# A change to a kernel

A Trainium2 kernel in Tile. Each change is traced through the code before it is run; then its result is given, and at the end why.

## The inputs

From the reference program:

~~~python
D_MODEL = 1024
BATCH = 1
SEQ = 512
DEPTH = 1
HEAD_DIM = 64
NSA_HEADS = D_MODEL // (2 * HEAD_DIM)
NSA_KV_GROUPS = max(1, NSA_HEADS // 4)
NSA_HPG = NSA_HEADS // NSA_KV_GROUPS
NSA_CMP_LEN = 32
NSA_CMP_STRIDE = 16
NSA_CMP_HID = 128
NSA_SEL_BLOCK = 64
NSA_SEL_TOP = 16
NSA_WINDOW = 512
NSA_Q_CHUNK = 64
MOBA_HEADS = D_MODEL // (2 * HEAD_DIM)
MOBA_BLOCK = 256
MOBA_TOP = 3
MOBA_Q_CHUNK = 32
N_EXPERTS = 32
TOP_K = 4
D_FF = 1024
SWIGLU_LIMIT = 7.0
SWIGLU_ALPHA = 1.702
MOE_BLOCK = 128
EPS = 1e-6
NEG = -1e30
FORCE_SCORE = 1e4
NSA_W = NSA_HEADS * HEAD_DIM
NSA_KV_W = NSA_KV_GROUPS * HEAD_DIM
MOBA_W = MOBA_HEADS * HEAD_DIM
MIX_W = NSA_W + MOBA_W
IN_WIDTHS = (NSA_W, NSA_KV_W, NSA_KV_W, NSA_KV_W, NSA_KV_W, NSA_KV_W, NSA_KV_W,
             3 * NSA_HEADS, MOBA_W, MOBA_W, MOBA_W)
IN_W = sum(IN_WIDTHS)
_gather_blocks = jax.vmap(jax.vmap(lambda blocks, idx: blocks[idx]))
CONV_C = 1024
CONV_W = 31
FOX_HEADS = 16
FOX_HD = 64
Q_BLOCK = 128
def setup_inputs(seed=0):
    out = dict(first_inputs(seed))
    for name, value in second_inputs(seed + 1).items():
        if name != "x":
            out[name + "_2"] = value
    return out
def setup_inputs(seed=0):
    import zlib
    import numpy as np
    out = dict(_drawn_inputs(seed))
    spreads = {}
    factors = {'ln1_g': 7.255,
     'ln2_g': 2.974,
     'nsa_q_gain': 8.0,
     'nsa_k_gain': 8.0,
     'moba_q_gain': 8.0,
     'moba_k_gain': 8.0,
     'router_b': 3.07,
     'exp_b1': 7.301,
     'exp_b2': 34.404,
     'norm1_g_2': 3.031,
     'conv_ln_g_2': 19.917,
     'conv_ln_b_2': 21.136,
     'normf_g_2': 8.233,
     'conv_b_2': 8.0,
     'norm2_g_2': 7.295}
    for name, (base, spread) in spreads.items():
        noise = np.random.default_rng([zlib.crc32(name.encode()), seed]).standard_normal(out[name].shape)
        drawn = base * np.exp(spread * noise) if base else spread * noise
        out[name] = jnp.asarray(drawn.astype(out[name].dtype))
    for name, factor in factors.items():
        out[name] = (out[name] * factor).astype(out[name].dtype)
    return out
~~~

## The kernel

This version passes the check below. Parts that the changes do not touch are left out, as marked.

~~~python
import itertools
import math
from contextlib import ExitStack
import numpy as np
import concourse.bacc as bacc
import concourse.bass as bass
import concourse.tile as tile
from concourse import mybir
from concourse.bass_utils import run_bass_kernel_spmd
F = mybir.dt.float32
FR = mybir.dt.float32r
BF = mybir.dt.bfloat16
# ... lines 13 to 15 left out
OP = mybir.AluOpType
AX = mybir.AxisListType
PSUM = bass.MemoryType.PSUM
NEG = -1e30
S, D = 512, 1024
TB, KC = 4, 8
# ... lines 22 to 33 left out
class Model:
    def __init__(self, tc, A, out):
        self.tc, self.nc, self.A, self.out = tc, tc.nc, A, out
# ... lines 37 to 39 left out
    def pool(self, name, bufs=1, side=None, space=None):
        kw = {}
        if side:
            kw["side"] = side
        if space is not None:
            kw["space"] = space
        p = self.tc.alloc_tile_pool(name=name, bufs=bufs, **kw)
        self.open.append(p)
        return p
    def close(self, *pools):
        for p in pools:
            p.release()
            self.open.remove(p)
# ... lines 53 to 56 left out
    def setup(self):
        nc, A = self.nc, self.A
        self.cst = c = self.pool("cst")
        self.per = self.pool("per")
        tc = self.tc
        self.x1_d = tc.dram_tile([S, D], F, name="x1_d")
        self.x_d = tc.dram_tile([S + CAP, D], F, name="x_d")
# ... lines 64 to 66 left out
        for tb in range(TB):
# ... lines 68 to 89 left out
    def x_tiles(self):
        self.xp = [self.per.tile([128, 2 * D], F, name="xt", bufs=2).rearrange("p (t d) -> p t d", t=2)
                   for _ in range(2)]
        self.xt = [self.xp[tb // 2][:, tb % 2] for tb in range(TB)]
# ... lines 94 to 96 left out
    def col(self, name, n=8):
        o = COLS[name]
        return self.colv[:, o:o + n]
    def split(self, hi, lo, src, hi_eng="a"):
        nc = self.nc
        if hi_eng == "a":
            nc.scalar.activation(hi, src, AF.Copy)
        else:
            nc.vector.tensor_copy(hi, src)
        nc.vector.tensor_tensor(lo, src, hi.bitcast(F), op=OP.subtract)
# ... lines 107 to 109 left out
        nc.tensor.matmul(ps, lh, rh, start=start, stop=False)
        nc.tensor.matmul(ps, lh, rl, start=False, stop=False)
        nc.tensor.matmul(ps, ll, rh, start=False, stop=stop)
    def transpose_in(self, psp, src, tb, hT, tag="tr", bufs=None):
        nc = self.nc
        for kq in range(2):
            ps = psp.tile([128, 4, 128], F, name="tr", tag=tag, bufs=bufs)
            for k in range(4):
                kk = kq * 4 + k
                nc.tensor.transpose(ps[:, k], src[:, kk * 128:(kk + 1) * 128], self.ident)
            hi, lo = (t[:, kq * 4:kq * 4 + 4, tb * 128:(tb + 1) * 128] for t in hT)
# ... lines 121 to 128 left out
    def rms_rows(self, pool, src, junk, n=TB):
        nc = self.nc
        ss = pool.tile([128, n], F, name="ss", bufs=2)
        for tb in range(n):
# ... lines 133 to 140 left out
        nc.scalar.activation(rs, ss, AF.Ln, bias=self.eps, scale=1.0 / D)
        nc.scalar.activation(rs, rs, AF.Exp, scale=-0.5)
# ... lines 143 to 148 left out
    def stream(self, pool, chunks, bufs=3, ahead=2, three=False):
        nc = self.nc
        raw, spl = {}, {}
        chunks = list(chunks)
# ... lines 153 to 155 left out
                raw[i] = pool.tile([128, KC, n], F, name="sraw", bufs=bufs)[:, :, :chunks[i].shape[2]]
                nc.sync.dma_start(raw[i], chunks[i])
        def split(i):
            if i < len(chunks):
                r = raw.pop(i)
                spl[i] = tuple(pool.tile([128, KC, n], FR, name=f"s{x}", bufs=ahead + 1)[:, :, :r.shape[2]]
                               for x in "hl")
                nc.scalar.activation(spl[i][0], r, AF.Copy)
                (self.low or nc.vector).tensor_tensor(spl[i][1], r, spl[i][0].bitcast(F), op=OP.subtract)
                load(i + bufs)
        for i in range(bufs):
            load(i)
        yield
        for i in range(ahead):
            split(i)
        yield
        if three:
            split(2)
            yield [spl.pop(i) for i in range(3)]
            for i in range(3, 3 + ahead):
                split(i)
            yield
        for i in range(3 if three else 0, len(chunks)):
            split(i + ahead)
            yield spl.pop(i)
    def zT(self, ps, w, hT):
        for k in range(KC):
            self.mm3(ps, [t[:, k] for t in w], [t[k] for t in hT], k == 0, k == KC - 1)
# ... lines 184 to 190 stand in the diff
            for tb in range(TB):
                nc.tensor.transpose(p2[:, tb * 128:tb * 128 + 128], t[:, tb * 128:tb * 128 + 128], self.ident)
            nc.scalar.activation(dst, p2.rearrange("p (t c) -> p t c", t=TB), AF.Copy)
# ... lines 194 to 201 stand in the diff
        def rest():
            p2 = mm()
            nc.tensor.matmul(p2[:, :n], self.blk, sq[:, :n], start=True, stop=True)
            rr = pool.tile([128, 512], F, name="rr", bufs=bufs)
            nc.scalar.activation(rr[:, :n], p2[:, :n], AF.Ln, bias=self.eps, scale=1.0 / 64)
            nc.scalar.activation(rr[:, :n], rr[:, :n], AF.Exp, scale=-0.5)
            t, r = sq[:, :n], rr[:, :n]
            nc.scalar.activation(t, r, AF.Square, scale=0.125)
# ... lines 210 to 215 stand in the diff
        for f in later:
            f()
    def ada_load(self, pool, g, a, bufs):
        t = pool.tile([128, 512], F, name="adaw", bufs=bufs)
        self.nc.sync.dma_start(t, self.A["ada_w"][a * 128:a * 128 + 128, g * 512:(g + 1) * 512])
        return t
    def ada_step(self, acc, src, k):
        nc, sil = self.nc, self.sil[:, k:k + 1]
        if k == 0:
            nc.vector.tensor_scalar(acc, src, sil, None, op0=OP.mult)
        else:
            nc.vector.scalar_tensor_tensor(acc, src, sil, acc, op0=OP.mult, op1=OP.add)
    def ada_sums(self, pool, gs, done, lag=4):
        nc = self.nc
        parts = [(g, a) for g in gs for a in range(KC)]
# ... lines 231 to 234 left out
        def step(i):
# ... lines 236 to 246 left out
            if k == lag - 1 and i > lag:
                done(g - 1, st.pop(g - 1))
        def last():
            done(gs[-1], st.pop(gs[-1]))
        for i in range(2):
            load(i)
        return [lambda i=i: step(i) for i in range(len(parts))] + [lambda: None] * lag + [last]
    def block1(self):
        nc, A = self.nc, self.A
        self.ws = self.pool("ws1")
# ... lines 257 to 272 stand in the diff
        def banks(*names):
            it = itertools.cycle(names)
            def take():
                n = next(it)
                return psa.tile([128, 512], F, name=n, bufs=2 if n == "ot" else 1)
            return take
        mm, tile, small = banks("mm", "ot"), banks("acc", "pt0", "pt1"), banks("sc0", "sc1")
# ... lines 280 to 286 left out
        cT = self.col("c")
# ... lines 288 to 330 left out
        for tb in range(TB):
# ... lines 332 to 339 left out
        for tb in range(TB):
            for kq in range(2):
                ps = tile().rearrange("p (k n) -> p k n", k=4)
                for k in range(4):
                    kk = kq * 4 + k
# ... lines 345 to 380 left out
            for i in range(2):
                part(i, k)
# ... lines 383 to 388 stand in the diff
            ps = tile()
            self.zT(ps, next(w1), hT)
            return ps
        iq = pb.tile([128, TB, 32], I32, name="iq")
        nc.gpsimd.iota(iq, pattern=[[128, TB], [-16, 32]], base=0, channel_multiplier=1)
        dc, ok, neg = (pb.tile([128, TB, 32], F, name=n) for n in ("dc", "ok", "neg"))
# ... lines 395 to 397 left out
        nc.vector.tensor_scalar(dc, dc, 15.5, None, op0=OP.subtract)
        ea = self.pool("ea", side="right")
        cw2 = ea.tile([128, 2, 64], F, name="cw2")
        nc.sync.dma_start(cw2, A["nsa_cmp_w2"].rearrange("v p m -> p v m"))
        hid = ea.tile([128, 2, 2, 32], F, name="hid")
# ... lines 403 to 406 left out
        def compress(v):
            ps = tile_T()
            kvp = ea.tile([128, 16, 2, 32], F, name="kvp", bufs=2)
            for g in range(2):
                nc.vector.tensor_copy(kvp[:, :, g, 31], self.col("pos", 32)[:, v * 16:v * 16 + 16])
                z = ps[64 * g:64 * g + 64].rearrange("p (n l o) -> p o l n", l=8, o=2)
                for o in range(2):
                    for a in range(2):
                        dst, src = kvp[64 * o:64 * o + 64, 8 * a:8 * a + 8, g, :31], z[:, o, :, a:a + 31]
                        if o == g:
                            nc.scalar.activation(dst, src, AF.Copy)
                        else:
                            nc.vector.tensor_copy(dst, src)
            def rest():
                p2 = small()[:, :64].rearrange("p (g n) -> p g n", g=2)
                for l in range(16):
                    nc.tensor.matmul(p2, cw1[v][:, l], kvp[:, l], start=l == 0, stop=l == 15)
                u = ea.tile([128, 2, 32], F, name="gu", bufs=2)
                b = ea.tile([128, 1], F, name="gb", bufs=2)
                nc.vector.tensor_copy(b, p2[:, 0, 31:32])
                nc.scalar.activation(u, p2, AF.Identity, bias=b)
                self.gelu(ea, hid[:, v], u, [128, 2, 32])
            self.later.append(rest)
        def compressed():
# ... lines 431 to 437 stand in the diff
            nc.vector.tensor_copy(vcc, p2)
        def gates(pool):
            ps = tile_T()
            t = pool.tile([32, S], F, name="gT")
            nc.scalar.activation(t, ps[:32], AF.Copy)
            def turn():
                p2 = mm()
                for tb in range(TB):
                    nc.tensor.transpose(p2[:, tb * 32:tb * 32 + 32], t[:, tb * 128:tb * 128 + 128],
                                        self.ident[:32, :32])
                nc.scalar.activation(gat, p2[:, :128].rearrange("p (t c) -> p t c", t=TB)[:, :, :24], AF.Copy)
                self.sigmoid(gat, gat)
            self.later.append(turn)
        compress(0)
# ... lines 452 to 459 stand in the diff
        self.close(ea)
        pm = self.pm = self.pool("pm", side="right")
        self.g2 = pm.tile([128, D], F, name="g2")
        at = self.pool("at1", side="right")
        mm = banks("mm")
        def work():
            take = banks("acc", "ot")
            for i in range(-2, 15):
# ... lines 468 to 471 left out
                for k in range(KC):
                    self.mm3(ps, [t[:, k] for t in w], [t[k] for t in hT], k == 0, k == KC - 1)
                    if k < KC - 1:
                        yield
                if i < 0:
# ... lines 477 to 489 stand in the diff
        bias, pcT, turns = {}, {}, {}
        half = lambda i: slice(64 * i, 64 * i + 64)
# ... lines 492 to 508 stand in the diff
                nc.vector.tensor_tensor(w[:, i], ps, cb, op=OP.add)
            m = at.tile([128, 2, TB, 1], F, name="cm", bufs=2)
            full = [128, 2, TB, 32]
            nc.vector.tensor_reduce(m, w, axis=AX.X, op=OP.max)
            nc.vector.tensor_tensor(w, w, m.to_broadcast(full), op=OP.subtract)
            nc.scalar.activation(w, w, AF.Exp)
            nc.vector.tensor_reduce(m, w, axis=AX.X, op=OP.add)
            nc.vector.reciprocal(m, m)
            for i in range(2):
                nc.vector.tensor_tensor(m[:, i, :, 0], m[:, i, :, 0], gv[:, :, i, j, 0], op=OP.mult)
                nc.vector.tensor_tensor(w[:, i], w[:, i], ok, op=OP.mult)
            nc.vector.tensor_tensor(w, w, m.to_broadcast(full), op=OP.mult)
            w2 = at.tile([128, TB, 2, 32], F, name="cw2")
            nc.vector.tensor_copy(w2, w.rearrange("p i t n -> p t i n"))
            def turn():
                p2 = psa.tile([64, S], F, name="pt0")
                for qb in range(TB):
                    nc.tensor.transpose(p2[:, qb * 128:qb * 128 + 128], w2[:, qb].rearrange("p i n -> p (i n)"),
                                        self.ident)
                pcT[j] = at.tile([64, S], F, name="pcT", bufs=2)
                nc.scalar.activation(pcT[j], p2, AF.Copy)
            turns[j] = turn
# ... lines 531 to 538 stand in the diff
            return f
        units = []
        def add(q, k, v, j, **kw):
            for qb in range(TB):
                qs = slice(qb * 128, qb * 128 + 128)
# ... lines 544 to 550 stand in the diff
                        o=lambda i, key=kw["key"], qs=qs: ots[key][half(i), qs],
                        start=not kw["gated"], stop=br == len(k) - 1))
                    if kw["gated"] and br == 0:
                        def pre(j=j, qs=qs, key=kw["key"]):
                            for i in range(2):
                                r = slice(32 * i, 32 * i + 32)
                                nc.tensor.matmul(ots[key][half(i), qs], vcc[r], pcT[j][r, qs], start=True, stop=False,
                                                 tile_position=(32 * i, 64 * i))
                        units[-1]["pre"] = pre
            first = units[-TB * len(k)]
            first["begin"] = kw["begin"]
            if kw["gated"]:
                units[2 - TB * len(k)]["begin"] = lambda: turns[j]()
            first_pre = first.get("pre")
            def open_o(key=kw["key"], first_pre=first_pre):
                self.flush()
                ots[key] = psa.tile([128, S], F, name="ot", bufs=2)
                if first_pre:
# ... lines 569 to 579 stand in the diff
            abr[g] = at.tile([1, 512], F, name="abr")
            nc.scalar.dma_start(abr[g], A["ada_b"][:, 512 * g:512 * g + 512])
        def done(g, acc):
            if g == 9:
                bias_row(10)
            def f():
                ps = mm()
                if g < 10:
                    column(ps[:, :4], acc, self.one[:, :1])
                    columns(ps[:, :4], g)
                else:
                    cs = slice(512 * g - 5120, 512 * g - 4608)
                    nc.tensor.matmul(ps, self.one, acc, start=True, stop=False)
                    nc.tensor.matmul(ps, self.one[:1], abr[g], start=False, stop=True)
                    nc.scalar.activation(self.g2[:, cs], ps, AF.Copy)
                    if g == 10:
# ... lines 596 to 607 stand in the diff
            del todo[:m]
            if self.later:
                self.later.pop(0)()
# ... lines 611 to 615 left out
        for _ in W:
            pass
        self.flush()
        self.raw, self.xg = {}, {}
# ... lines 620 to 626 stand in the diff
        self.moe_start()
        psm = self.pool("psm1b", space=PSUM)
        mm = lambda: psm.tile([128, 512], F, name="mm", bufs=2)
        pso = self.pool("pso", space=PSUM)
        rw, rwa = (o1.tile([128, KC, 32], F, name=n) for n in ("rw", "rwa"))
        nc.scalar.dma_start(rw, A["router_w"].rearrange("(k p) n -> p k n", p=128))
        self.rb = pm.tile([128, 32], F, name="rb")
        nc.scalar.dma_start(self.rb, bcast_rows(A["router_b"], 32))
# ... lines 635 to 638 left out
        nc.vector.scalar_tensor_tensor(aff[:, 8:], mcol[:, 32:40], 1.0, self.col("ln2_g"), op0=OP.add, op1=OP.mult)
# ... lines 640 to 646 left out
        for j in range(8):
# ... lines 648 to 657 left out
            def turn(j=j, x1=x1, cols=cols):
                pl = pso.tile([128, TB, 32], F, name="pl")
                p2 = pso.tile([128, TB, 128], F, name="yt", bufs=2)
# ... lines 661 to 664 left out
                if j == 0:
                    nc.vector.tensor_copy(self.lg, pl)
                    pb = pso.tile([128, 32], F, name="pb")
# ... lines 668 to 686 left out
    def router(self):
        nc, A, c = self.nc, self.A, self.pm
# ... lines 689 to 721 left out
        for tb in range(TB):
            nc.vector.scalar_tensor_tensor(lg[:, tb], lg[:, tb], rs[:, tb:tb + 1], self.rb, op0=OP.mult, op1=OP.add)
        for tb in range(TB):
            nc.vector.max(mx[:, tb], lg[:, tb])
        for tb in range(TB):
# ... lines 727 to 733 left out
        ot = rt.tile([128, TB, 4, 2, 32], BF, name="ot")
        for tb in range(TB):
# ... lines 736 to 744 left out
        for tb in range(TB):
# ... lines 746 to 748 left out
        for tb in range(TB):
# ... lines 750 to 754 left out
        at = rt.tile([128, TB, 4, 128], BF, name="at")
        big = [128, 4, 128]
        pi = psr.tile([128, 2, 32], F, name="pi")
        for tb in range(TB):
# ... lines 759 to 763 left out
        for tb in range(TB):
# ... lines 765 to 782 left out
    def gates(self, psm, tok, cf, place, mx, oh, at, rank, io):
# ... lines 784 to 812 left out
        for tb in range(TB):
# ... lines 814 to 834 left out
        self.close(rt)
    def attend(self, units, pool, psp, scb=2, awb=2):
        nc = self.nc
        N = len(units)
        st = [None] * N
        def scores(u):
            if "begin" in u:
                u["begin"]()
            n = 128 * (u["qb"] + 1)
            s = dict(n=n, ps=[])
# ... lines 845 to 851 stand in the diff
            return s
        def soft(u, s):
# ... lines 854 to 856 left out
            for i in range(2):
                w = pool.tile([128, 512], F, name=f"aw{i}", bufs=awb)
                m = pool.tile([128, 1], F, name=f"am{i}", bufs=2)
                nc.vector.tensor_tensor_reduce(w[:, :n], s["ps"][i][:, :n], u["bias"](i), -1.0, 3e38,
                                               OP.add, OP.min, m)
                p = pool.tile([128, 512], F, name=f"ap{i}", bufs=3)
                nc.scalar.activation(p[:, :n], w[:, :n], AF.Exp, scale=-1.0, bias=m,
# ... lines 864 to 913 left out
    def moe_start(self):
        nc, A = self.nc, self.A
# ... lines 916 to 925 left out
        tiles = {}
# ... lines 927 to 954 left out
                self.raw[i] = self.per.tile([128, 2 * D], F, name="xt", bufs=2)
# ... lines 956 to 964 left out
    def moe_split(self, i, eng=None):
        nc = self.nc
        if i < 32 * 24:
            t, h = divmod(i, 2)
            src = self.raw[t][:, h * D:h * D + D]
            hi, lo = (self.ms.tile([128, D], FR, name=f"e{n}", bufs=5) for n in ("hi", "lo"))
# ... lines 971 to 977 left out
    def moe(self):
        nc, A = self.nc, self.A
# ... lines 980 to 993 left out
            return tuple(mo.tile([128, KC, 128], FR, name=f"xgT{i}", bufs=2) for i in "hl")
# ... lines 995 to 1015 left out
            sg = mo.tile([128, 512], F, name="sg", bufs=1)
# ... lines 1017 to 1026 left out
            hi, lo = (mo.tile([128, 4, 128], FR, name=f"gT{i}") for i in "hl")
# ... lines 1028 to 1118 left out
                        hi, lo = (mo.tile([128, 512], FR, name=f"gT{i}") for i in "hl") if n else \
                            (self.ms.tile([128, D], FR, name=f"e{i}", bufs=5)[:, :512] for i in ("hi", "lo"))
# ... lines 1121 to 1133 left out
        for tb in range(TB):
# ... lines 1135 to 1144 left out
    def overflow(self):
        nc, A, tc = self.nc, self.A, self.tc
        with tc.If(self.most > CAP):
# ... lines 1148 to 1150 left out
            for tb in range(TB):
# ... lines 1152 to 1154 left out
                for kq in range(2):
                    ps = pso.tile([128, 4, 128], F, name="otr")
                    for k in range(4):
                        kk = kq * 4 + k
# ... lines 1159 to 1168 left out
    def overflow_expert(self, ov, pso, hT, e):
        nc, A = self.nc, self.A
# ... lines 1171 to 1181 left out
        for tb in range(TB):
# ... lines 1183 to 1219 left out
    def norm_T(self, pool, psp, ss, gain, hT, tag="mm", bufs=None, first=None, each=None):
# ... lines 1221 to 1223 left out
        for tb in range(TB):
# ... lines 1225 to 1229 left out
        for k in range(KC):
# ... lines 1231 to 1236 left out
            hi, lo = (t[k] for t in hT)
# ... lines 1238 to 1254 left out
    def block2(self):
        nc, A = self.nc, self.A
        self.ws = self.pool("ws", side="right")
        self.w2 = self.stream(self.ws, (A["w2"][i * 128:(i + 1) * 128].rearrange("p (k n) -> p k n", k=KC)
# ... lines 1259 to 1265 stand in the diff
        nc.vector.memset(one, 1.0 / D)
        cp = b2.tile([96, S], BF, name="cpart")
        R = b2.tile([96, S], BF, name="R")
# ... lines 1269 to 1271 left out
        mm = lambda: psm.tile([128, 512], F, name="mm", bufs=3)
# ... lines 1273 to 1275 left out
        self.norm_T(nt, psn, ss, self.col("n1g"), hT, first=lambda: next(self.w2),
                    each=self.along(mm(), hT, self.w2))
        self.close(psn, nt)
        at = self.pool("at2", side="right")
        psa = self.pool("psa2", space=PSUM)
        fm = self.col("foxmask", 34)
# ... lines 1282 to 1285 left out
        def tile_T(src=hT):
            ps = mm()
            self.zT(ps, next(self.w2), src)
            return ps
        def forget():
# ... lines 1291 to 1296 left out
            nc.scalar.activation(lf[1], lf[1], AF.Ln, bias=1.0)
            nc.vector.scalar_tensor_tensor(lf[0], lf[0], 0.0, lf[1], op0=OP.min, op1=OP.subtract)
            nc.vector.memset(lf[1], 0.0)
            nc.vector.tensor_tensor_scan(lf[2], lf[0], lf[1], 0.0, OP.add, OP.add)
            bt = conv[3].bitcast(BF)[:96, :S]
            c = lf[2][:96]
            nc.vector.tensor_copy(cp, c)
            for i in (1, 2):
                nc.vector.tensor_tensor(c, c, cp if i == 1 else bt, op=OP.subtract)
                nc.vector.tensor_copy(bt, c)
                nc.vector.tensor_copy(cp[32 * i:32 * i + 32], bt[32 * i:32 * i + 32])
            nc.vector.tensor_scalar(R, cp, fm[:96, 0:1], fm[:96, 1:2], op0=OP.mult, op1=OP.add)
        def value(j):
# ... lines 1310 to 1319 stand in the diff
            nc.vector.tensor_scalar(o, z[:, :S], taps[:, 31 * j:31 * j + 1], self.col("conv_b")[:, j:j + 1],
                                    op0=OP.mult, op1=OP.add)
# ... lines 1322 to 1325 left out
            if j == 1:
                todo.append(lambda: nc.gpsimd.tensor_tensor(total, conv[0], o, op=OP.add))
# ... lines 1328 to 1333 left out
        def gate(dst):
            nc.scalar.activation(dst, tile_T(), AF.Tanh, scale=0.5)
        sgb = []
        def work():
# ... lines 1338 to 1346 stand in the diff
                yield
                yield
            for j in range(8):
                gate(v[j])
                yield
            for j in range(8):
                gate(sgb[j])
                yield
        L = [None] * 8
        def make(j):
            L[j] = at.tile([96, 2, S], BF, name="L", bufs=2)
            for i in range(2):
                h = 2 * j + i
                nc.vector.tensor_scalar(L[j][:, i], cp, fm[:96, 2 + 2 * h:3 + 2 * h], fm[:96, 3 + 2 * h:4 + 2 * h],
                                        op0=OP.mult, op1=OP.add)
        def evac(j, ot):
            def f():
                q[j], k[j] = again("q", j), again("k", j)
                nc.scalar.activation(q[j], ot, AF.Copy)
                nc.vector.tensor_tensor(k[j], ot, q[j].bitcast(F), op=OP.subtract)
            return f
        units = []
        half = lambda i: slice(64 * i, 64 * i + 64)
        for j in range(8):
# ... lines 1371 to 1385 stand in the diff
        W = work()
        for _ in range(4):
# ... lines 1388 to 1394 stand in the diff
        self.flush()
        self.low = None
        while todo:
            background(6)
        self.close(psa, at)
# ... lines 1400 to 1404 left out
        cv = list(conv)
        ps = psl.tile([128, S], F, name="lsum", bufs=2)
        next(W)
        nc.tensor.matmul(ps, one, total, start=True, stop=True)
# ... lines 1409 to 1412 left out
        ps = psl.tile([128, S], F, name="lsum", bufs=2)
# ... lines 1414 to 1429 left out
        def norm(j):
            u = cv[j]
            nc.vector.tensor_tensor(u, u, lf[1], op=OP.mult)
            nc.scalar.activation(u, u, AF.Identity, scale=self.col("conv_ln_g")[:, j:j + 1],
                                 bias=self.col("conv_ln_b")[:, j:j + 1])
            sg = silu[j] = pl.tile([128, S], F, name="sg", bufs=6)
            nc.scalar.activation(sg, u, AF.Tanh, scale=0.5)
            nc.vector.scalar_tensor_tensor(sg, sg, 1.0, u, op0=OP.add, op1=OP.mult)
        def split(j):
            sg = silu[j]
            conv[j] = again("conv", j)
            nc.scalar.activation(hT[0][j], sg, AF.Copy, scale=0.5)
            nc.vector.scalar_tensor_tensor(conv[j], sg, 0.5, hT[0][j].bitcast(F), op0=OP.mult, op1=OP.subtract)
        silu = {}
        ahead = 0
        for _ in W:
# ... lines 1446 to 1465 left out
        for j in range(8):
# ... lines 1467 to 1469 left out
            def turn(j=j, t=t):
                p2 = psl.tile([128, TB, 128], F, name="lsum", bufs=2)
# ... lines 1472 to 1498 left out
        self.psa = self.pool("psa6", space=PSUM)
        self.uraw, self.usp, self.act = {}, {}, {}
        self.done = 0
# ... lines 1502 to 1507 left out
    def split_u(self, i, eng):
        if i < 128:
            r = self.uraw.pop(i)
            hi = self.du.tile([128, KC, 128], FR, name="uh", bufs=2)
            lo = self.du.tile([128, KC, 128], FR, name="ul", bufs=2)
# ... lines 1513 to 1522 left out
        hi, lo = self.usp.pop(i)
        ps = self.psa.tile([128, 384], F, name="a", bufs=2)
# ... lines 1525 to 1533 left out
        nc, A = self.nc, self.A
        self.peer_start()
        psp = self.pool("ps4", bufs=2, space=PSUM)
        mm = lambda: psp.tile([128, 512], F, name="mm")
# ... lines 1538 to 1542 left out
                         each=self.along(psp.tile([128, 512], F, name="mm"), hT, self.w2))
# ... lines 1544 to 1552 left out
        keys = {}
        def load_keys(h):
            keys[h] = pq.tile([128, 2, 128], F, name="keys", bufs=2)
# ... lines 1556 to 1608 left out
        def ranks(h, tb=every):
# ... lines 1610 to 1612 left out
        def codes(h, eng, tb=every):
            eq, _, code = (t[:, tb] for t in st[h])
            eng.tensor_tensor(eq, eq, code[:, :, None, :].to_broadcast(eq.shape), op=OP.mult)
        def gather(h, tb=every):
# ... lines 1617 to 1704 left out
        at = self.done
# ... lines 1706 to 1740 left out
    def peer(self):
        nc, A, pp = self.nc, self.A, self.pp
# ... lines 1743 to 1754 left out
        def split(i):
            if i < 128:
                r = raw.pop(i)
                hi = dn.tile([128, D], FR, name="vh", bufs=2)
                lo = dn.tile([128, D], FR, name="vl", bufs=2)
                nc.scalar.activation(hi, r, AF.Copy)
                nc.vector.tensor_tensor(lo, r, hi.bitcast(F), op=OP.subtract)
                spl[i] = hi, lo
                load(i + 2)
# ... lines 1764 to 1791 left out
            ah, al = (dn.tile([128, 384], FR, name=f"a{x}", bufs=2) for x in "hl")
            self.split(ah, al, a)
            return ah, al
        def second(i, a):
            hi, lo = spl.pop(i)
# ... lines 1797 to 1816 left out
        done = 0
        half = [slice(512 * n, 512 * n + 512) for n in range(2)]
        ss4, rs4 = (dn.tile([128, TB], F, name=n) for n in ("ss", "rs"))
        ss, rs = ([t[:, (i + 1) % 4:(i + 1) % 4 + 1] for i in range(TB)] for t in (ss4, rs4))
        def add(tb):
            x = self.xt[tb]
            if tb < 3:
                for n in range(2):
                    nc.vector.tensor_tensor(x[:, half[n]], x[:, half[n]], out[tb][n], op=OP.add)
            else:
                nc.vector.tensor_tensor(x, x, acc, op=OP.add)
            junk = dn.tile([128, D], F, name="vr", bufs=2)
            nc.scalar.activation(junk, x, AF.Square, accum_out=ss[tb])
            y = dn.tile([128, D], F, name="gu", bufs=NG)
            if tb == 2:
                self.rms_end(dn, ss4[:, :2], rs4[:, :2])
                for i in (3, 0):
                    store(i, y4[i])
            (nc.vector if tb == 2 else nc.gpsimd).tensor_tensor(y, x, g, op=OP.mult)
            nc.scalar.activation(rs[tb], ss[tb], AF.Ln, bias=self.eps, scale=1.0 / D)
            nc.scalar.activation(rs[tb], rs[tb], AF.Exp, scale=-0.5)
            return y
# ... lines 1839 to 1867 left out
        for tb in (3, 0, 1, 2):
            y4[tb] = add(tb)
        self.rms_end(dn, ss4[:, 2:], rs4[:, 2:])
        for tb in (1, 2):
            store(tb, y4[tb])
        self.close(psp, dn, self.dx, self.psa, self.du, pp)
    def sigmoid(self, out, z):
        nc = self.nc
        nc.vector.tensor_scalar(out, z, -80.0, None, op0=OP.max)
        nc.scalar.activation(out, out, AF.Exp, scale=-1.0)
        nc.vector.tensor_scalar(out, out, 1.0, None, op0=OP.add)
        nc.vector.reciprocal(out, out)
    def gelu(self, pool, out, u, shape):
# ... lines 1881 to 1883 left out
        nc.vector.tensor_scalar(t, t, 0.044715, 1.0, op0=OP.mult, op1=OP.add)
        nc.vector.tensor_tensor(t, t, u, op=OP.mult)
        nc.vector.tensor_scalar(t, t, 2 * math.sqrt(2 / math.pi), None, op0=OP.mult)
# ... lines 1887 to 1892 stand in the diff
    f = lambda n: np.asarray(inp[n])
    col = lambda v: np.ascontiguousarray(v.reshape(-1, 128).T)
    parts, off = [], 0
    def put(name, a):
        nonlocal off
        COLS[name] = off
        parts.append(a)
        off += a.shape[1]
    put("c", col(f("c")[0]))
    put("ln1_g", col(f("ln1_g")[0]))
    put("ada_b", col(f("ada_b")[0, :5120]))
    put("ln2_g", col(f("ln2_g")[0]))
    put("n1g", col(f("norm1_g_2")))
    put("n2g", col(f("norm2_g_2")))
    two = lambda v: np.concatenate([v, v]).reshape(128, 1)
    put("nqg", two(f("nsa_q_gain")[0]))
    put("nkg", two(f("nsa_k_gain")[0]))
    put("mqg", two(f("moba_q_gain")[0]))
    put("mkg", two(f("moba_k_gain")[0]))
# ... lines 1912 to 1914 left out
    for n in ("conv_b", "conv_ln_g", "conv_ln_b"):
        put(n, col(f(n + "_2")))
    put("fox_bf", np.tile(f("fox_bf_2"), 8).reshape(128, 1))
    p = np.arange(128) % 32
    fm = np.zeros((128, 34), np.float32)
# ... lines 1920 to 1923 left out
    out = {"colv": np.ascontiguousarray(np.concatenate(parts, 1))}
    out["x"] = f("x")[0]
    w = f("w_in")[0]
# ... lines 1927 to 1935 stand in the diff
    out["w1"] = np.concatenate([ktile(a) for a in chunks], 0)
    out["router_w"], out["router_b"] = f("router_w")[0], f("router_b")
    w1 = f("exp_w1")[0].reshape(32, 4, 2, 128, 2, 2, 512).transpose(0, 5, 1, 3, 2, 4, 6).reshape(32, 8, 128, 2048)
    w2 = f("exp_w2")[0].reshape(32, 4, 2, 128, 1024).transpose(0, 1, 3, 2, 4).reshape(32, 4, 128, 2048)
    out["exp_w"] = np.concatenate([w1, w2], 1).reshape(32 * 12 * 128, 2048)
    out["exp_b"] = np.concatenate([f("exp_b1")[0], f("exp_b2")[0]], 1)
# ... lines 1942 to 1945 left out
    chunks = [np.tile(w[:, 5120:5136], (1, 8))]
    for j in range(8):
        chunks += [cut(w, o, j) for o in (2048, 3072, 4096, 1024, 0)]
    for a, o, n in ((w, 5136, 8), (w, 6160, 8), (f("w_fox_out_2"), 0, 8), (f("w_conv_out_2"), 0, 8),
                    (f("w_out_2"), 0, 8), (f("peer_wq_2"), 0, 16)):
        chunks += [cut(a, o, j) for j in range(n)]
# ... lines 1952 to 1955 left out
    ks = np.stack([f("peer_k1_2"), f("peer_k2_2")])
# ... lines 1957 to 1981 left out
~~~

## The check

Each version is built for the chip and then run in the instruction-level simulator with its race detector on. The run must end, and the outputs must be finite and agree with the reference within bounds. A version can fail by a data race, a semaphore race, a deadlock, NaN or inf, wrong values, a read of memory that it has not written, or a refusal by the build. The simulator fills memory that was never written with NaN and refuses most reads of bytes that still belong to an earlier tile. Tile gives a tile its slot at its first write; tiles of one tag take their slots in the order in which the code first writes them, while other ready work may be reordered; a deadlock over slots is found when the kernel is built.

## Change 1, to the kernel above

~~~diff
--- before.py
+++ after.py
@@ -184,7 +184,7 @@
         self.flush()
     def turned(self, dst, ps, pool, mm, after=None):
         nc = self.nc
-        t = pool.tile([128, S], F, name="vT", bufs=1)
+        t = pool.tile([128, S], F, name="hn")
         nc.scalar.activation(t, ps, AF.Copy)
         def turn():
             p2 = mm()
@@ -194,8 +194,25 @@
             if after:
                 after()
         self.later.append(turn)
-    def head_norm(self, pool, mm, ps, gain, out, n=512, bufs=1):
+    def split_queries(self, A, src, scale=1.0):
         nc = self.nc
+        for i in range(2):
+            h, o = slice(64 * i, 64 * i + 64), slice(64 - 64 * i, 128 - 64 * i)
+            nc.scalar.activation(A[i][h], src[h], AF.Copy, scale=scale)
+            nc.vector.scalar_tensor_tensor(A[i][o], src[h], scale, A[i][h].bitcast(F), op0=OP.mult, op1=OP.subtract)
+    def split_keys(self, B, L, src):
+        nc = self.nc
+        for i in range(2):
+            h, o = slice(64 * i, 64 * i + 64), slice(64 - 64 * i, 128 - 64 * i)
+            nc.scalar.activation(B[i][h], src[h], AF.Copy)
+            nc.scalar.activation(B[i][o], src[h], AF.Copy)
+            nc.vector.tensor_tensor(L[i][h], src[h], B[i][h].bitcast(F), op=OP.subtract)
+    def zero_other(self, L):
+        for i in range(2):
+            self.nc.vector.memset(L[i][64 - 64 * i:128 - 64 * i].bitcast(F), 0.0)
+    def head_norm(self, pool, mm, ps, gain, done, n=512, bufs=1):
+        nc = self.nc
+        out = pool.tile([128, 512], F, name="hn", bufs=bufs)[:, :n]
         sq = pool.tile([128, 512], F, name="sq", bufs=2)
         nc.scalar.activation(sq[:, :n], ps, AF.Square)
         nc.scalar.activation(out, ps, AF.Copy, scale=-0.5)
@@ -210,6 +227,7 @@
             nc.vector.scalar_tensor_tensor(t, p2[:, :n], 64e-6, t, op0=OP.add, op1=OP.mult)
             nc.vector.scalar_tensor_tensor(r, t, -3.0, r, op0=OP.add, op1=OP.mult)
             nc.vector.scalar_tensor_tensor(out, out, gain, r, op0=OP.mult, op1=OP.mult)
+            done(out)
         self.later.append(rest)
     def flush(self):
         later, self.later = self.later, []
@@ -257,16 +275,20 @@
         w1 = self.stream(self.ws, (A["w1"][i * 128:(i + 1) * 128].rearrange("p (k n) -> p k n", k=KC)
                                    for i in range(31)), three=True)
         pa = self.pool("p1a")
-        qn, qm, km = ([pa.tile([128, S], F, name=f"{n}{j}") for j in range(4)] for n in ("qn", "qm", "km"))
+        two = lambda p, n: [p.tile([128, S], FR, name=f"{n}{i}") for i in range(2)]
+        qn, qm = ([two(pa, f"{n}{j}_") for j in range(4)] for n in ("qn", "qm"))
         cat = [None] * 8, [None] * 8
         mcol = pa.tile([128, 40], F, name="mcol")
         self.sil = pa.tile([128, 8], F, name="sil")
         qg = pa.tile([128, 2], F, name="qg")
         pb = self.pool("p1b")
-        ks, kw = (pb.tile([128, S], F, name=n) for n in ("ks", "kw"))
         vs, vw, *vm = (pb.tile([128, TB, 128], F, name=f"v{i}") for i in range(6))
         gat = pb.tile([128, TB, 24], F, name="gat")
-        kcT = pb.tile([128, 32], F, name="kcT")
+        kcT = [pb.tile([128, 32], F, name=f"kcT{i}") for i in range(2)]
+        def keys_twice(src):
+            for i in range(2):
+                for o in range(2):
+                    nc.vector.tensor_copy(kcT[i][64 * o:64 * o + 64], src[64 * i:64 * i + 64])
         vcc = pb.tile([64, 64], F, name="vcc")
         hT = self.new_hT()
         psa = self.pool("psa", space=PSUM)
@@ -383,6 +405,22 @@
         for k in range(4, KC):
             part(2, k)
         self.close(st)
+        nc.scalar.dma_start(self.x_d[S:, :], self.xt[0])
+        ks, kw = ([[t[:, 2 * i], t[:, 2 * i + 1]] for i in range(2)] for t in (
+            self.per.tile([128, 4, S], FR, name="xt", bufs=2) for _ in range(2)))
+        for K in (ks, kw):
+            self.zero_other(K[1])
+        pk = self.pool("p1k")
+        km = [None] * 4
+        queries = lambda A: lambda src: self.split_queries(A, src)
+        keys = lambda K: lambda src: self.split_keys(*K, src)
+        def parts(t, src):
+            self.split(*t, src)
+        def moba_keys(j):
+            def f(src):
+                km[j] = [pk.tile([128, S], FR, name=f"km{i}", bufs=2) for i in range(2)]
+                parts(km[j], src)
+            return f
         def tile_T():
             if pre:
                 return pre.pop(0)
@@ -431,7 +469,7 @@
             p2 = small()[:, :32]
             for g in range(2):
                 nc.tensor.matmul(p2[64 * g:64 * g + 64], cw2[:, 0], hid[:, 0, g], start=True, stop=True)
-            self.head_norm(ea, mm, p2, self.col("nkg", 1), kcT, 32, bufs=2)
+            self.head_norm(ea, mm, p2, self.col("nkg", 1), keys_twice, 32, bufs=2)
             p2 = small()[:64, :64]
             for g in range(2):
                 nc.tensor.matmul(p2[32 * g:32 * g + 32], hid[:, 1, g], cw2[:, 1], start=True, stop=True)
@@ -452,8 +490,8 @@
         next(w1)
         compress(1)
         for i, t in enumerate((ks, kw)):
-            self.head_norm(ea, mm, tile_T(), self.col("nkg", 1), t, bufs=2)
-        self.head_norm(ea, mm, tile_T(), qg[:, 0:1], qn[0], bufs=2)
+            self.head_norm(ea, mm, tile_T(), self.col("nkg", 1), keys(t), bufs=2)
+        self.head_norm(ea, mm, tile_T(), qg[:, 0:1], queries(qn[0]), bufs=2)
         compressed()
         gates(ea)
         self.flush()
@@ -477,13 +515,13 @@
                     self.turned((vs, vw)[i], ps, at, mm)
                     yield
                     continue
-                j, r = (i + 1, 0) if i < 3 else ((i - 3) // 3, i % 3 + 1)
+                r, j = WORK[i]
                 if r == 0:
-                    self.head_norm(at, mm, ps, qg[:, 0:1], qn[j])
+                    self.head_norm(at, mm, ps, qg[:, 0:1], queries(qn[j]))
                 elif r == 1:
-                    self.head_norm(at, mm, ps, qg[:, 1:2], qm[j])
+                    self.head_norm(at, mm, ps, qg[:, 1:2], lambda src, j=j: parts(qm[j], src))
                 elif r == 2:
-                    self.head_norm(at, mm, ps, self.col("mkg", 1), km[j])
+                    self.head_norm(at, mm, ps, self.col("mkg", 1), moba_keys(j))
                 else:
                     self.turned(vm[j], ps, at, mm)
                 yield
@@ -492,17 +530,17 @@
         gv = gat.rearrange("p t (g j b) -> p t g j b", g=2, b=3)
         def biases(key, heads):
             self.flush()
-            bias[key] = at.tile([128, 2, 512], F, name="bias", bufs=2)
+            bias[key] = at.tile([128, 2, 512], F, name="bias")
             for i, h in enumerate(heads):
                 nc.vector.scalar_tensor_tensor(bias[key][:, i], self.dist, 2.0 ** -(h + 1), self.maskneg,
                                                op0=OP.mult, op1=OP.add)
         def begin(j):
             biases(j, (j, j + 4))
-            w = at.tile([128, 2, TB, 32], F, name="cw", bufs=2)
+            w = at.tile([128, 2, TB, 32], F, name="cw")
             for i in range(2):
                 ps = psa.tile([128, TB, 32], F, name=f"sc{i}")
                 for qb in range(TB):
-                    nc.tensor.matmul(ps[:, qb], qn[j][half(i), qb * 128:qb * 128 + 128], kcT[half(i)],
+                    nc.tensor.matmul(ps[:, qb], qn[j][i][:, qb * 128:qb * 128 + 128].bitcast(F), kcT[i],
                                      start=True, stop=True)
                 cb = at.tile([128, TB, 32], F, name="cb", bufs=2)
                 nc.vector.scalar_tensor_tensor(cb, dc, -(2.0 ** -(j + 4 * i + 1)), neg, op0=OP.mult, op1=OP.add)
@@ -531,8 +569,7 @@
         def evac(j, ot):
             def f():
                 m, n = divmod(j, 4)
-                hi = pa.tile([128, S], FR, name=("qn", "qm")[m] + str(n))
-                lo = pa.tile([128, S], FR, name=("lo", "km")[m] + str(n))
+                hi, lo = two(pa, f"{('qn', 'qm')[m]}{n}_")
                 nc.scalar.activation(hi, ot(), AF.Copy)
                 nc.vector.tensor_tensor(lo, ot(), hi.bitcast(F), op=OP.subtract)
                 cat[0][j], cat[1][j] = hi, lo
@@ -544,7 +581,7 @@
                 n = 128 * (qb + 1)
                 for br, (kk, vv) in enumerate(zip(k, v)):
                     units.append(dict(
-                        qb=qb, q=[q[half(i), qs] for i in range(2)], k=[kk[half(i), :n] for i in range(2)],
+                        qb=qb, qk=lambda i, q=q, kk=kk, qs=qs, n=n: kk(q, i, qs, n),
                         bias=lambda i, key=kw["key"], qb=qb: bias[key][:, i, 384 - 128 * qb:],
                         gate=gv[:, qb, :, j, br + 1] if kw["gated"] else None,
                         v=[[vv[:, kb, half(i)] for kb in range(TB)] for i in range(2)],
@@ -569,11 +606,17 @@
                     first_pre()
             first["pre"] = open_o
             units[-1]["after"] = evac(kw["key"], lambda key=kw["key"]: ots[key])
+        stacked = lambda K: lambda q, i, qs, n: [(q[i][:, qs], k[i][:, :n]) for k in K]
+        def three(j):
+            def f(q, i, qs, n):
+                (qh, ql), (kh, kl) = (t[half(i), qs] for t in q), (t[half(i), :n] for t in km[j])
+                return (qh, kh), (ql, kh), (qh, kl)
+            return f
         ots = {}
         for j in range(4):
-            add(qn[j], (ks, kw), (vs, vw), j, key=j, gated=True, begin=lambda j=j: begin(j))
+            add(qn[j], (stacked(ks), stacked(kw)), (vs, vw), j, key=j, gated=True, begin=lambda j=j: begin(j))
         for j in range(4):
-            add(qm[j], (km[j],), (vm[j],), j, key=4 + j, gated=False,
+            add(qm[j], (three(j),), (vm[j],), j, key=4 + j, gated=False,
                 begin=lambda j=j: biases(4 + j, (2 * j, 2 * j + 1)))
         abr = {}
         def bias_row(g):
@@ -596,12 +639,15 @@
                         bias_row(11)
             self.later.append(f)
         todo = self.ada_sums(at, range(4, 12), done)
-        nc.scalar.dma_start(self.x_d[S:, :], self.xt[0])
         W = work()
         n = 8
         for _ in range(n):
             next(W)
         for t, _ in enumerate(self.attend(units, at, psa, scb=1, awb=1)):
+            if t == 8 * TB:
+                self.x_tiles()
+                for tb in range(TB):
+                    nc.sync.dma_start(self.xt[tb], A["x"][tb * 128:(tb + 1) * 128, :])
             m = 2 - t % 2
             for f in todo[:m]:
                 f()
@@ -620,7 +666,7 @@
         self.order = order()
         for i in range(4):
             self.moe_load(i)
-        self.close(psa, at, pb)
+        self.close(psa, at, pk, pb)
         o1 = self.pool("o1")
         biases = self.moe_biases(o1)
         next(biases)
@@ -845,7 +891,9 @@
             for i in range(2):
                 ps = psp.tile([128, 512], F, name=f"sc{i}", bufs=scb)
                 extra = u.get("add")
-                nc.tensor.matmul(ps[:, :n], u["q"][i], u["k"][i], start=True, stop=extra is None)
+                pairs = u["qk"](i)
+                for a, (q, k) in enumerate(pairs):
+                    nc.tensor.matmul(ps[:, :n], q, k, start=a == 0, stop=extra is None and a == len(pairs) - 1)
                 if extra is not None:
                     nc.tensor.matmul(ps[:, :n], *extra(i), start=False, stop=True)
                 s["ps"].append(ps)
@@ -1259,7 +1307,8 @@
                                         for i in range(97)))
         next(self.w2)
         b2 = self.pool("b2")
-        q, k, v, conv = ([b2.tile([128, S], F, name=f"{n}{j}") for j in range(8)] for n in ("q", "k", "v", "conv"))
+        q, k, qk = [None] * 8, [None] * 8, [None] * 8
+        v, conv = ([b2.tile([128, S], F, name=f"{n}{j}") for j in range(8)] for n in ("v", "conv"))
         def again(n, j):
             return b2.tile([128, S], FR, name=f"{n}{j}")
         one = b2.tile([128, 128], F, name="one")
@@ -1310,10 +1359,10 @@
             self.turned(v[j].rearrange("p (t c) -> p t c", t=TB), tile_T(), at, mm)
         def convolve(j):
             ps = tile_T()
-            sg = at.tile([128, S], F, name="sg", bufs=2)
+            sg = at.tile([128, S], F, name="sg")
             nc.scalar.activation(sg, ps, AF.Tanh, scale=0.5)
             ps = tile_T()
-            z = at.tile([128, 30 + S], F, name="zc", bufs=4)
+            z = at.tile([128, 30 + S], F, name="zc", bufs=3)
             nc.gpsimd.memset(z[:, :30], 0.0)
             nc.vector.scalar_tensor_tensor(z[:, 30:], sg, 1.0, ps, op0=OP.add, op1=OP.mult)
             o = conv[j]
@@ -1338,9 +1387,14 @@
             forget()
             yield
             for j in range(8):
-                for t, sc in ((q, 0.125), (k, 1.0)):
-                    nc.scalar.activation(t[j], tile_T(), AF.Copy, scale=sc)
-                    yield
+                qk[j] = again("q", j), again("k", j), *(at.tile([128, S], FR, name=f"k{x}", bufs=2) for x in "hl")
+                qh, ql, kh, kl = qk[j]
+                ps = tile_T()
+                nc.scalar.activation(qh, ps, AF.Copy, scale=0.125)
+                nc.vector.scalar_tensor_tensor(ql, ps, 0.125, qh.bitcast(F), op0=OP.mult, op1=OP.subtract)
+                yield
+                self.split(kh, kl, tile_T())
+                yield
                 value(j)
                 yield
                 convolve(j)
@@ -1371,15 +1425,15 @@
             ot = psa.tile([128, S], F, name="ot")
             for qb in range(TB):
                 n = 128 * (qb + 1)
-                qs = slice(qb * 128, qb * 128 + 128)
+                sl = slice(qb * 128, qb * 128 + 128)
                 units.append(dict(
-                    qb=qb, q=[q[j][half(i), qs] for i in range(2)],
-                    k=[k[j][half(i), :n] for i in range(2)],
-                    add=lambda i, j=j, qs=qs, n=n: (L[j][:, i, qs], R[:, :n]),
+                    qb=qb, qk=lambda i, j=j, sl=sl, n=n: [(qk[j][a][half(i), sl], qk[j][b][half(i), :n])
+                                                 for a, b in ((0, 2), (1, 2), (0, 3))],
+                    add=lambda i, j=j, sl=sl, n=n: (L[j][:, i, sl], R[:, :n]),
                     bias=lambda i, qb=qb: self.maskneg[:, 384 - 128 * qb:], gate=None,
                     v=[[v[j][:, kb * 128 + 64 * i:kb * 128 + 64 * i + 64] for kb in range(TB)]
                        for i in range(2)],
-                    o=lambda i, ot=ot, qs=qs: ot[half(i), qs], start=True, stop=True))
+                    o=lambda i, ot=ot, sl=sl: ot[half(i), sl], start=True, stop=True))
             if j < 7:
                 units[-3]["begin"] = lambda j=j: make(j + 1)
             units[-1]["after"] = evac(j, ot)
@@ -1388,7 +1442,7 @@
             next(W)
         make(0)
         self.low = nc.gpsimd
-        for t, _ in enumerate(self.attend(units, at, psa, scb=1)):
+        for t, _ in enumerate(self.attend(units, at, psa, scb=1, awb=1)):
             for _ in range(2 if t % 4 == 2 else 1):
                 background(6)
                 next(W)
@@ -1887,6 +1941,8 @@
         self.sigmoid(t, t)
         nc.vector.tensor_tensor(out, t, u, op=OP.mult)
 COLS = {}
+WORK = [(0, 1), (0, 2), (0, 3), (1, 0), (1, 1), (1, 2), (1, 3), (3, 0), (2, 0), (3, 1), (2, 1), (3, 2), (2, 2),
+        (3, 3), (2, 3)]
 def ktile(a):
     return np.ascontiguousarray(a.reshape(8, 128, -1).transpose(1, 0, 2).reshape(128, -1))
 def layout(inp):
@@ -1927,9 +1983,8 @@
     cut = lambda a, o, j=0: a[:, o + 128 * j:o + 128 * j + 128]
     wq = w[:, :512].reshape(1024, 2, 4, 64).transpose(0, 2, 1, 3).reshape(1024, 512)
     chunks = [cut(w, o) for o in (512, 640, 768, 1024)] + [cut(wq, 0)]
-    chunks += [np.tile(w[:, 1280:1304], (1, 6))[:, :128], cut(w, 896), cut(w, 1152)] + [cut(wq, 0, j) for j in (1, 2, 3)]
-    for j in range(4):
-        chunks += [cut(w, o, j) for o in (1304, 1816, 2328)]
+    chunks += [np.tile(w[:, 1280:1304], (1, 6))[:, :128], cut(w, 896), cut(w, 1152)]
+    chunks += [cut(w, (1304, 1816, 2328)[r - 1], j) if r else cut(wq, 0, j) for r, j in WORK]
     wo = f("w_out")[0]
     wo = np.concatenate([wo[:512].reshape(2, 4, 64, D).transpose(1, 0, 2, 3).reshape(512, D), wo[512:]], 0)
     chunks += [cut(wo, 0, j) for j in range(8)]
~~~

### Trace

1. Hunks, in order.
 - `turned`: tag `vT` becomes `hn`.
 - New `split_queries`, `split_keys`, `zero_other`; `head_norm` allocates `hn` and calls `done(out)`.
 - Block 1: `qn`/`qm` become FR pairs `qn{j}_{i}`; `ks`, `kw` leave `p1b`; two `kcT` tiles.
 - `xt` slots hold `ks`/`kw`; pool `p1k`; `km` rotates with bufs=2.
 - `keys_twice`, `WORK` order, `bias` and `cw` bufs 1, new score operands, `evac` tags.
 - `x` reloaded at `t == 8 * TB`; `pk` closed.
 - `attend` issues several matmuls per score bank.
 - Block 2: `q{j}`/`k{j}` hold query hi/lo; keys in `kh`/`kl`; `sg`, `zc`, `awb` shrink.
 - `layout` reorders the `w1` chunks.

2. Can `hn` block in `ea`, where bufs=2? The line that ends `zT` is `self.flush()`, so every computed `tile_T` runs the pending rests. `three=True` feeds precomputed tiles to `pre`, which return without a flush. If `pre` holds chunks 0, 1 and 2, they serve the two `compress` calls and `ks`. The `ks` norm writes hn#1. The `kw` tile flushes rest#1, then hn#2 is written. The query tile flushes again, then hn#3. `compressed` adds a fourth with only #3 pending: two live, two slots. `gates` flushes both. No write waits on a rest that follows it.

3. In `at`, `hn` has one slot, shared by `head_norm` and `turned`. Each work item has 7 + 1 = 8 yields. The first eight nexts make item -2, whose `turn` is queued; `biases` flushes at `begin(0)`. Seventeen items give 136 yields, 128 over 48 units, about 2.7 per unit. One `later` entry is popped per unit, and an ada entry joins about every 5 units. The exact `next(W)` rate is in left-out lines. At the rate that the totals imply, each rest precedes the next item's write, and flushes at `biases` and `open_o` help.

4. Does `split_queries` place data correctly? For i=1, h = 64:128, o = 0:64. `A[1][64:128]` gets hi, `A[1][0:64]` gets `src[h] - hi`. Both SBUF inputs start at 64, so the quadrant hazard in the Trainium skill's "VectorE: DVE Perf Modes" page does not arise; only the output start differs. `split_keys` writes hi to both halves and lo to `L[i][h]`; `zero_other` fills the rest. All 128 rows of each operand are written before reading. The first product is qh·kh + ql·kh, the second qh·kl + 0. That is the three-term product.

5. Indexing of `ks`: `[[t[:, 2*i], t[:, 2*i+1]] for i in range(2)]` gives K[0] = blocks 0, 1 and K[1] = blocks 2, 3. `split_keys(*K, src)` takes B=K[0], L=K[1]. `stacked` picks `k[i]` for k in K. Consistent.

6. `kcT[i]` takes `src[64i:64i+64]` into both halves, so (qh + ql)·k results from K=128 in fp32 (`bitcast(F)` against F). `keys_twice` runs in the rest flushed by `gates`, before `begin(0)`.

7. Could the `xt` reuse lose x? The tile is 4·512·4 = 8192 bytes, equal to 2·1024·4. `x_d[S:, :]` is read from `xt[0]` before the memsets in program order, so the slot's release covers that DMA. The reload is issued at t=32. The gated units are 4·4·2 = 32, numbered 0 to 31. `attend`'s loop is partly left out; with a score per trip, unit 31 is scored by t=31. The `x_tiles` writes wait only on earlier readers, so the sync queue has no cycle. The residual reads come after the loop.

8. `km` rotation: `WORK` positions 8, 10, 12, 14 are km0 to km3. At three yields per unit, item i ends near t = 8(i+2)/3: km0 26.7, km1 32, km2 37.3, km3 42.7. Readers are units 32-35, 36-39, 40-43, 44-47. km2 needs km0's slot after unit 35; km3 needs km1's after 39. Each is also ready before its own readers: 40 and 44, with a flush in `biases`. At 2.7 per unit, km2 falls near 42, so three per unit is the rate that also meets the old km3 at item 14. The rate is unseen; the ordering fits it.

9. Step 8's last remark needs care: the old code had `km[3]` at item 13 and `vm[3]` at item 14, `vm[3]` also needed at unit 44. The new km3 at item 14 is due at about the same time. The schedule demand is therefore nearly unchanged.

10. Chunks: 4+1+1+2 = 8, then 15 in `WORK`, then 8: 31 as streamed. `(1304, 1816, 2328)[r - 1]` maps r=1 to qm, 2 to km, 3 to vm, matching the branches.

11. Space. `pa`: 16 tiles of 2 KiB, formerly 12 plus four `lo` tiles: equal. `pb` loses 4 KiB and gains 128 B; `pk` adds 8 KiB; `at` loses 4 KiB of `bias` and 1 KiB of `cw`: a fall of about 1 KiB. During `ea`, `pk` and `hn` add 8 KiB net, but `pm` and `at` do not exist then. Pools close `pk` then `pb`, in stack order.

12. Score group: the first pair has `start`, the last has `stop` only without `extra`. sc0 and sc1 are separate banks. In block 2 the order is three FR matmuls, then the BF one with `start=False`. Sums are retained.

13. Block 2 space: `kh`, `kl` at bufs=2 take 8192 B. Savings are 2048 (`sg`), 2168 (`zc`), 4096 (`aw0`, `aw1`): 8312. `q{j}`/`k{j}` keep their tags and size.

14. Block 2 timing: the rewritten loop keeps five yields per j (query, key, value, two after `convolve`), against five nexts per four units. After four nexts, value0 is done. t=2 makes q1 and k1, before unit 4. k2 is written at t=6, after units 0-3. `qk[j]` is filled before its lambda runs. Background runs 30 steps per j, about one tap set, so three `zc` slots suffice.

15. `memset(...bitcast(F), 0.0)` feeds an FR operand. Zero needs no rounding; the Trainium skill does not say whether a builder checks the producer's dtype.

16. Ranking: no certain fault. The riskiest access is the `xt` slot reuse, closed by the 32 gated units preceding `if t == 8 * TB`. Residual risks are the hidden `next(W)` rate and the fp32 zero fill. The forecast is a pass.

Verdict before the run: it passes the check (chance of passing: 77 in 100).

### Result

The version passed the check.

## Why change 1 passed

A near version deadlocked:

~~~text
DeadlockException: Deadlock detected!
Tile sraw_3004 (needed by I-3005, InstDMACopy from kernel.py::157) is waiting for a slot of tag 'sraw' (without tag= or offset=, a tile's tag is its name) of pool 'ws1' (bufs=3); all of that tag's slots are held by sraw_2357, sraw_2578, sraw_2759.
Tile km0_2935 (needed by I-2937, InstActivation from kernel.py::103) is waiting for a slot of tag 'km0' (without tag= or offset=, a tile's tag is its name) of pool 'p1k' (bufs=2); all of that tag's slots are held by km0_1767, km0_2348.
[cut]
~~~

From that version to this one:

~~~diff
--- before.py
+++ after.py
@@ -516,5 +516,5 @@
                     yield
                     continue
-                j, r = (i + 1, 0) if i < 3 else ((i - 3) // 3, i % 3 + 1)
+                r, j = WORK[i]
                 if r == 0:
                     self.head_norm(at, mm, ps, qg[:, 0:1], queries(qn[j]))
@@ -1942,4 +1942,6 @@
         nc.vector.tensor_tensor(out, t, u, op=OP.mult)
 COLS = {}
+WORK = [(0, 1), (0, 2), (0, 3), (1, 0), (1, 1), (1, 2), (1, 3), (3, 0), (2, 0), (3, 1), (2, 1), (3, 2), (2, 2),
+        (3, 3), (2, 3)]
 def ktile(a):
     return np.ascontiguousarray(a.reshape(8, 128, -1).transpose(1, 0, 2).reshape(128, -1))
@@ -1982,7 +1984,6 @@
     wq = w[:, :512].reshape(1024, 2, 4, 64).transpose(0, 2, 1, 3).reshape(1024, 512)
     chunks = [cut(w, o) for o in (512, 640, 768, 1024)] + [cut(wq, 0)]
-    chunks += [np.tile(w[:, 1280:1304], (1, 6))[:, :128], cut(w, 896), cut(w, 1152)] + [cut(wq, 0, j) for j in (1, 2, 3)]
-    for j in range(4):
-        chunks += [cut(w, o, j) for o in (1304, 1816, 2328)]
+    chunks += [np.tile(w[:, 1280:1304], (1, 6))[:, :128], cut(w, 896), cut(w, 1152)]
+    chunks += [cut(w, (1304, 1816, 2328)[r - 1], j) if r else cut(wq, 0, j) for r, j in WORK]
     wo = f("w_out")[0]
     wo = np.concatenate([wo[:512].reshape(2, 4, 64, D).transpose(1, 0, 2, 3).reshape(512, D), wo[512:]], 0)
~~~

The easiest break is the key rotation. `km[j] = [pk.tile([128, S], FR, name=f"km{i}", bufs=2) for i in range(2)]` gives each tag two slots, so pair 2 needs pair 0's slot, which is free only after the units of key 4 (32 to 35) have read it.

The line that keeps it right is `r, j = WORK[i]`, with `WORK` placing keys 0 to 3 at items 8, 10, 12 and 14. The near version's `((i - 3) // 3, i % 3 + 1)` places them at 4, 7, 10 and 13. At three `next(W)` per unit (the rate is in left-out lines), pair 2 is finished near trip 32 there, before units 33 to 35 are issued. Here it comes near 37.3.

The message fits: `km0_2935` waits while `km0_1767` and `km0_2348` hold both slots; the message does not number the pairs, but this fits pairs 2, 0 and 1 in that order. Its activation is the hi copy in `split`. `sraw_3004` waits too, likely because the weight stream stalls behind it. The rest of the cycle is cut.

The deciding rule comes from the message and the stated slot rule: when all of its tag's slots are held, a first write waits until an earlier tile of its tag is released.

On a chip. No chip run of this version is shown, and a pass in the simulator leaves that open.

The trace in hindsight. The forecast was right, and step 8 decided it: it found the rotation and compared each pair's write with the last reader of the slot. Its "the old km3 at item 14" is false. `(i - 3) // 3, i % 3 + 1` gives key 3 at item 13, as step 9 then states. Step 16 ranks the `xt` slot reuse as the riskiest access, whereas the near version broke at the rotation of step 8. Step 8's three-per-unit rate is a guess over left-out lines. Step 3 derives 128/48, about 2.7, and also rests on them. Step 7 rests on the unseen loop of `attend`, step 2 on what `pre` holds. The pass settles for this build and simulator the doubts on `hn`, the `xt` slots, the rate and the zero fill of step 15.

To carry over. When per-item tiles become a rotating tag, compare the place where each new tile is first written with the last reader of the tile whose slot it takes, in the producer's actual work order.
